# A change to a kernel

A Trainium2 kernel in raw Bass. Each change is traced through the code before it is run; then its result is given, and at the end why.

## The inputs

From the reference program:

~~~python
D_MODEL = 1024
BATCH = 1
SEQ = 256
DEPTH = 2
N_MIXERS = 2
N_POOL_LAYERS = (DEPTH + 1) // 2
N_ATTN_LAYERS = DEPTH // 2
POOL_WINDOWS = (2, 4, 8, 16)
N_POOL_GROUPS = len(POOL_WINDOWS)
POOL_GROUP_DIM = D_MODEL // N_POOL_GROUPS
HEAD_DIM = 64
N_Q_HEADS = D_MODEL // HEAD_DIM
N_KV_HEADS = 4
GQA_GROUP = N_Q_HEADS // N_KV_HEADS
WINDOW = 128
BLOCK = 128
ROPE_THETA = 500000.0
ROT_DIM = HEAD_DIM // 4
D_FF = 2816
LN_EPS = 1e-5
DEEPNORM_ALPHA = (2 * DEPTH) ** 0.25
DEEPNORM_BETA = (8 * DEPTH) ** -0.25
NEG_INF = -1e30
kernel_name = "hybrid_pool_swa_sink_macaron_deepnorm"
_drawn_inputs = setup_inputs
def setup_inputs(seed: int = 0) -> dict:
    key = jax.random.key(seed)
    ks = jax.random.split(key, 16)
    f32 = jnp.float32
    D, F = D_MODEL, D_FF
    QKV = (N_Q_HEADS + 2 * N_KV_HEADS) * HEAD_DIM
    x = jax.random.normal(ks[0], (BATCH, SEQ, D), f32)
    offs = jax.random.randint(ks[1], (BATCH, 1), 0, 1024, dtype=jnp.int32)
    positions = jnp.arange(SEQ, dtype=jnp.int32)[None, :] + offs
    ln_g = 1.0 + 0.02 * jax.random.normal(ks[2], (DEPTH, 3, D), f32)
    ln_b = 0.02 * jax.random.normal(ks[3], (DEPTH, 3, D), f32)
    ffn_w_gate = jax.random.normal(ks[4], (DEPTH, 2, D, F), f32) * D ** -0.5
    ffn_w_up = jax.random.normal(ks[5], (DEPTH, 2, D, F), f32) * D ** -0.5
    ffn_w_down = jax.random.normal(ks[6], (DEPTH, 2, F, D), f32) * (F ** -0.5 * DEEPNORM_BETA)
    pool_w = jax.random.normal(ks[7], (N_POOL_LAYERS, N_POOL_GROUPS, POOL_GROUP_DIM, POOL_GROUP_DIM), f32) * (POOL_GROUP_DIM ** -0.5 * DEEPNORM_BETA)
    pool_b = 0.01 * jax.random.normal(ks[8], (N_POOL_LAYERS, D), f32)
    pool_scale = 1.0 + 0.1 * jax.random.normal(ks[9], (N_POOL_LAYERS, D), f32)
    attn_w_qkv = jax.random.normal(ks[10], (N_ATTN_LAYERS, D, QKV), f32) * D ** -0.5
    attn_b_qkv = 0.01 * jax.random.normal(ks[11], (N_ATTN_LAYERS, QKV), f32)
    attn_sinks = 0.5 * jax.random.normal(ks[12], (N_ATTN_LAYERS, N_Q_HEADS), f32)
    attn_w_o = jax.random.normal(ks[13], (N_ATTN_LAYERS, N_Q_HEADS * HEAD_DIM, D), f32) * ((N_Q_HEADS * HEAD_DIM) ** -0.5 * DEEPNORM_BETA)
    attn_b_o = 0.01 * jax.random.normal(ks[14], (N_ATTN_LAYERS, D), f32)
    return {"x": x, "positions": positions, "ln_g": ln_g, "ln_b": ln_b,
            "ffn_w_gate": ffn_w_gate, "ffn_w_up": ffn_w_up, "ffn_w_down": ffn_w_down,
            "pool_w": pool_w, "pool_b": pool_b, "pool_scale": pool_scale,
            "attn_w_qkv": attn_w_qkv, "attn_b_qkv": attn_b_qkv, "attn_sinks": attn_sinks,
            "attn_w_o": attn_w_o, "attn_b_o": attn_b_o}
def setup_inputs(seed=0):
    import zlib
    import numpy as np
    out = dict(_drawn_inputs(seed))
    spreads = {}
    factors = {'pool_b': 8.0, 'attn_b_qkv': 8.0, 'attn_sinks': 8.0, 'attn_b_o': 8.0}
    for name, (base, spread) in spreads.items():
        noise = np.random.default_rng([zlib.crc32(name.encode()), seed]).standard_normal(out[name].shape)
        drawn = base * np.exp(spread * noise) if base else spread * noise
        out[name] = __import__('jax').numpy.asarray(drawn.astype(out[name].dtype))
    for name, factor in factors.items():
        out[name] = (out[name] * factor).astype(out[name].dtype)
    return out
~~~

## The kernel

This version passes the check below. Parts that the changes do not touch are left out, as marked.

~~~python
import math
from contextlib import ExitStack
import numpy as np
import concourse.bass as bass
from concourse import mybir
P = 128
D = 1024
S = 256
F = 2816
KT = D // P
TT = S // P
UNITS = F // P
FFNS = 4
HD = 64
NQ = 16
NKV = 4
ROT = 16
HALF = ROT // 2
THETA = 500000.0
WINDOWS = (2, 4, 8, 16)
GC = D // len(WINDOWS)
ALPHA = 4.0 ** 0.25
EPS = 1e-5
SCALE = HD ** -0.5
NEG = -1e30
LAST = 3
QKV_UNITS = 6
POOL_UNITS = 2
WO_UNITS = 8
RAW_UNITS = 2
DIRECT = (0, 1, UNITS - 1)
WIDE = UNITS - len(DIRECT)
G0 = [0, UNITS, 2 * UNITS, 3 * UNITS + QKV_UNITS]
D0 = [0, UNITS + POOL_UNITS, 2 * UNITS + POOL_UNITS, 3 * UNITS + POOL_UNITS + WO_UNITS]
G_QKV = 3 * UNITS
D_POOL = UNITS
D_WO = 3 * UNITS + POOL_UNITS
X0 = [g - RAW_UNITS for g in G0]
X_QKV = G_QKV - RAW_UNITS
EXTRA = 2
G_SLOTS = 3
D_SLOTS = 4
T_EVENT = {1: 1, 2: 2, 3: 3, 4: 4}
FFN_NORM = [0, 2, 3, 5]
FFN_EVENT = [0, 1, 2, 4]
QKV_EVENT = 3
def trunk_kernel(nc, x, positions, ln_g, ln_b, w_gate, w_up, w_down, pool_w, pool_b, pool_scale,
# ... lines 48 to 51 left out
    ALU = mybir.AluOpType
    ACT = mybir.ActivationFunctionType
    AX = mybir.AxisListType
    with ExitStack() as ctx:
        def sb(name, shape, dt=f32):
            return ctx.enter_context(nc.sbuf_tensor(name, shape, dt))
        def sem(name):
            return ctx.enter_context(nc.semaphore(name))
        raw_g = sb("raw_g", [P, 2, 2, 2048])
        raw_d = sb("raw_d", [P, 2, 2, 1024])
        g_hi = sb("g_hi", [P, G_SLOTS, 2048], f32r)
        g_lo = sb("g_lo", [P, G_SLOTS, 2048], f32r)
        d_hi = sb("d_hi", [P, D_SLOTS, 1024], f32r)
        d_lo = sb("d_lo", [P, D_SLOTS, 1024], f32r)
        xT = sb("xT", [P, KT, 2, S], f32r)
        xT_hi, xT_lo = xT[:, :, 0, :], xT[:, :, 1, :]
        hT_hi = sb("hT_hi", [P, D_SLOTS, S], f32r)
        hT_lo = sb("hT_lo", [P, D_SLOTS, S], f32r)
        xn = sb("xn", [P, TT, D])
        q_sb = sb("q_sb", [P, TT, 512])
        kx = sb("kx", [P, 1024 + 256 + P])
        gu = sb("gu", [P, 2, 2, S])
        hf_sink = sb("hf_sink", [P, 4 * (P + 1)])
        hf = hf_sink[:, 0:2 * S].rearrange("p (a s) -> p a s", a=2)
        gb = sb("gb", [P, 2, D])
        aux = sb("aux", [P, 1536])
        cst = sb("cst", [P, 4, P])
        stats = sb("stats", [P, 2, 6])
        mv = sb("mv", [P, 2, 2])
        rstd = sb("rstd", [P, 2, 2])
        mhalf = sb("mhalf", [P, 1])
        pos_i = sb("pos_i", [P, TT], i32)
        ang = sb("ang", [P, 8, TT, HALF])
        invf = sb("invf", [P, HALF])
        rot = sb("rot", [P, TT, 3, HALF])
        sinkb = sb("sinkb", [P, NQ])
        sm = sb("sm", [P, 2, 6, 4])
        vd = sb("vd", [P, TT, NKV, HD])
        qT = sb("qT", [P, KT, S])
        kT = sb("kT", [P, NKV, S])
        band = qT[:, :, :].rearrange("p k s -> p (k s)")[:, 0:4 * 384].rearrange("p (g c) -> p g c", g=4)
        xf = qT[:, :, :].rearrange("p k s -> p (k s)").rearrange("p (t k s) -> p t k s", t=TT, k=KT)
        uT = [v.rearrange("p (k s) -> p k s", k=KT) for v in (q_sb[:, :, :].rearrange("p t c -> p (t c)"), kT[:, :, :].rearrange("p g s -> p (g s)"))]
        pool_s = q_sb[:, :, :].rearrange("p t c -> p (t c)")
        pool_bs = kT[:, :, :].rearrange("p g s -> p (g s)")
        kd = kx[:, 0:1024].rearrange("p (t g e d) -> p t g e d", t=TT, g=NKV, e=2)
        sc = [gu[:, :, :, :].rearrange("p u a s -> p (u a s)")[:, 0:4 * (P + 1)].rearrange("p (h j) -> p h j", h=4),
              hf_sink[:, :].rearrange("p (h j) -> p h j", h=4)]
        pT0 = kx[:, 0:512].rearrange("p (h q) -> p h q", h=4)
        pT1 = gb[:, 1, :].rearrange("p (b h q) -> p b h q", b=2, h=4)
        ps = ctx.enter_context(nc.psum_tensor("ps", [P, 8, 512], f32))
        ACC = [[ps[:, 2 * t + h, :] for h in range(2)] for t in range(TT)]
        WORK = 4
        g_in = [sem("g_in0"), sem("g_in1")]
        unit0_in = [sem("unit0_gate_in"), sem("unit0_up_in"), sem("unit0_down_in")]
        d_in = [sem("d_in0"), sem("d_in1")]
        g_hi_done = sem("g_hi_done")
        g_lo_done = sem("g_lo_done")
        d_hi_done = sem("d_hi_done")
        d_lo_done = sem("d_lo_done")
        d_scaled = sem("pool_weights_scaled")
        bias_done = sem("pool_bias_done")
        g_used = sem("g_used")
        d_used = sem("d_used")
        low_done = sem("gate_up_low_read")
        gu_done = sem("gate_up_read")
        silu_done = sem("silu_done")
        hf_done = sem("hf_done")
        h_hi_done = sem("h_hi_done")
        h_lo_done = sem("h_lo_done")
        acc_done = sem("acc_done")
        stat_done = sem("stat_done")
        cen_done = sem("cen_done")
        rstd_done = sem("rstd_done")
        xn_done = sem("xn_done")
        tr_done = sem("tr_done")
        xf_lo_done = sem("xf_lo_done")
        xf_up_done = sem("xf_up_done")
        x_hi_done = sem("x_hi_done")
        x_lo_done = sem("x_lo_done")
        res_done = sem("res_done")
        u_done = sem("u_done")
        u_sb = sem("u_sb")
        x_in = [sem("x_in0"), sem("x_in1")]
        small_in = sem("small_in")
        band_in = sem("band_in")
        scale_in = sem("ln_scale_in")
        offset_in = sem("ln_offset_in")
        aux_in = sem("aux_in")
        b_o_in = sem("b_o_in")
        tokens_done = sem("gate_up_tokens_done")
        hT_ps = sem("hT_ps")
        ident_in = sem("ident_in")
        cst_in = sem("cst_in")
        consts = sem("consts")
        sink_in = sem("sink_in")
        ang_done = sem("ang_done")
        sin_done = sem("sin_done")
        order = sem("dve_order")
# ... lines 151 to 169 left out
        WO_AT = ((), (), (2, 3), (), (4, 5), (6,), (7,), ())
        TASKS = [(g, n) for g in range(NKV) for n in range(TT)]
        def ln_scale(n):
            return aux[:, 0:D] if n == 1 else gb[:, 0, :]
        def ln_offset(n):
            return kx[:, 0:D] if n == 1 else aux[:, 0:D] if n == 4 else gb[:, 1, :]
        def d_count(E):
            return E - (POOL_UNITS if E > D_POOL else 0)
        def pool_raw(j):
            return raw_d[:, (D_POOL // 2) % 2, j, :]
        def after(eng, s, value):
            if not isinstance(value, int) or value > 0:
                eng.wait_ge(s, value)
        def raw_unit(G, half):
            c = raw_g[:, (G // 2) % 2, half, :].rearrange("p (k f) -> p k f", k=KT)
            return c[:, :, (G % 2) * P:(G % 2 + 1) * P]
        def raw_qkv(G, half):
            return raw_g[:, (G // 2) % 2, G % 2, half * 1024:(half + 1) * 1024].rearrange("p (k f) -> p k f", k=KT)
        def g_slot(f, u):
            if f is None:
                return (0, EXTRA, 1, 0, 1, 0)[u]
            if f > 0 and u == 1:
                return EXTRA
            return (u == 0) * (f > 1) if f > 0 and u < 2 else (u - 1) % 2 if f == 1 else u % 2
        def next_splits(f, u, it):
            if 1 <= u < UNITS - 2:
                return [(f, u + 2, it)]
            if f in (1, 2) and u == UNITS - 2:
                return [next_first(f, 0)]
            return []
        def next_first(f, u):
            return (f + 1 if f != 2 else None, u)
        def hT_bank():
            return ACC[0][0].rearrange("p (u s) -> p u s", u=2)
        def tokens_bank(t):
            return ps[:, WORK + 2 + t, :].rearrange("p (u m f) -> p u m f", u=2, m=2)
        def g_half(buf, slot, half):
            return buf[:, slot, half * 1024:(half + 1) * 1024].rearrange("p (k f) -> p k f", k=KT)
        def split_unit(f, u):
            return (X_QKV + u, G_QKV + u, raw_qkv) if f is None else (X0[f] + u, G0[f] + u, raw_unit)
        def unit_bank(u, m):
            return ps[:, WORK + 2 * (u % 2) + m, :]
        def x_bank(e, t, q):
            return ps[:, WORK + 2 * t + q, :] if e == QKV_EVENT else ACC[t][q]
        two_banks = ps[:, WORK:WORK + 2, :].rearrange("p b (h j) -> p (b h) j", h=2)
        rtmp = kx[:, 1024:1280].rearrange("p (a h j) -> p a h j", a=2, h=8)
# ... lines 216 to 218 left out
        def _(sp):
# ... lines 220 to 225 left out
            def load_gate_up(f, c, it=0):
                C = G0[f] // 2 + c
                if f == 0 and c == 2:
                    sp.wait_ge(g_used, RAW_UNITS)
                elif f > 0 or c > 2:
                    sp.wait_ge(g_lo_done, 2 * (X0[f] + 2 * c - 2) + 8 * it)
                dst = raw_g[:, C % 2, :, :].rearrange("p m (k f) -> p m k f", k=KT)
                for m, w in enumerate((gate_v, up_v)):
                    sp.dma_start(dst[:, m], w[f, :, :, bass.ds(2 * P * c + 4 * P * it, 2 * P)]).then_inc(g_in[C % 2], 16)
            def load_down(f, c, it=0):
                E = D0[f] // 2 + c
                after(sp, d_lo_done, d_count(2 * (E - 1)) + 4 * it)
                if E == D_POOL // 2 + 2:
                    sp.wait_ge(acc_done, 8)
                for m in range(2):
                    sp.dma_start(raw_d[:, E % 2, m, :], down_v[f, :, bass.ds(2 * c + m + 4 * it, 1), :].rearrange("p a d -> p (a d)")).then_inc(d_in[E % 2], 16)
            def load_d(E, srcs):
                after(sp, d_lo_done, d_count(2 * (E - 1)))
                for m, src in enumerate(srcs):
                    dst = raw_d[:, E % 2, m, :]
                    sp.dma_start(dst.rearrange("p (g d) -> p g d", g=4) if len(src.shape) == 3 else dst, src).then_inc(d_in[E % 2], 16)
            first = raw_g[:, 0, :, :].rearrange("p m (k f) -> p m k f", k=KT)
            for t in range(TT):
                sp.dma_start(xn[:, t, :], x[0, t * P:(t + 1) * P, :]).then_inc(x_in[t], 16)
                sp.dma_start(first[:, t, :, 0:P], (gate_v, up_v)[t][0, :, :, 0:P]).then_inc(unit0_in[t], 16)
            for m, w in enumerate((gate_v, up_v)):
# ... lines 252 to 257 left out
            for f in range(FFNS):
# ... lines 259 to 271 left out
                if f == 2:
                    for i, j in enumerate((2, 0, 1)):
                        C = G_QKV // 2 + i
# ... lines 275 to 284 left out
            for t in range(TT):
                for h in range(2):
                    sp.wait_ge(y_done, 2 * t + h + 1)
                    sp.dma_start(out[0, t * P:(t + 1) * P, 512 * h:512 * (h + 1)], xn[:, t, 512 * h:512 * (h + 1)]).then_inc(out_done, 16)
            sp.wait_ge(out_done, 64)
        @block.gpsimd
        def _(gp):
# ... lines 292 to 298 left out
            def load_scale(n):
                gp.dma_start(ln_scale(n), ln_g[n // 3, n % 3:n % 3 + 1, :].to_broadcast([P, D])).then_inc(scale_in, 16)
            def load_offset(n):
                gp.dma_start(ln_offset(n), ln_b[n // 3, n % 3:n % 3 + 1, :].to_broadcast([P, D])).then_inc(offset_in, 16)
            def low_half(f, u, half):
                X, G, src = split_unit(f, u)
                gp.wait_ge(g_hi_done, 2 * X + half + 1)
                gp.wait_ge(g_lo_done, 2 * X + half)
                gp.tensor_tensor(g_half(g_lo, g_slot(f, u), half), src(G, half), g_half(g_hi, g_slot(f, u), half).bitcast(f32),
                                 ALU.subtract).then_inc(g_lo_done, 1)
# ... lines 309 to 331 left out
            gp.wait_ge(aux_in, 32)
            gp.tensor_tensor(pool_bs, pool_bs, pool_s, ALU.mult).then_inc(bias_done, 1)
            gp.wait_ge(bias_done, 1)
            gp.tensor_scalar(pool_bs, pool_bs, 1.0 / ALPHA, None, ALU.mult).then_inc(bias_done, 1)
            gp.wait_ge(bias_done, 2)
            gp.wait_ge(offset_in, 16)
            gp.tensor_tensor(ln_offset(0), ln_offset(0), pool_bs, ALU.add).then_inc(bias_done, 1)
            gp.wait_ge(scale_in, 16)
            load_scale(1)
            load_offset(1)
            gp.wait_ge(d_in[(D_POOL // 2) % 2], 32 * (D_POOL // 4 + 1))
            gp.wait_ge(d_scaled, 1)
            gp.tensor_tensor(pool_raw(1), pool_raw(1), pool_s, ALU.mult).then_inc(d_scaled, 1)
            for n in range(6):
                if n > 0:
# ... lines 347 to 357 left out
                for t in range(TT):
# ... lines 359 to 362 left out
                    elif t == 0 and n in (2, 3):
                        low_half(*next_first(n - 1, 1), 1)
                    gp.wait_ge(stat_done, 2 * n + t + 1)
                    gp.tensor_tensor(rstd[:, t, 1:2], rstd[:, t, 0:1], mhalf[:, :], ALU.pow).then_inc(rstd_done, 1)
        def attention_act(act, g_split, d_split):
            def wo_split(k):
                d_split(D_WO + k)
            def duplicate(t):
                act.wait_ge(qkv_sb, t + 1)
                act.activation(kd[:, t, :, 1, :], kd[:, t, :, 0, :], ACT.Copy).then_inc(dup_done, 1)
            def transposed(c, t):
                act.wait_ge(qkT_ps, 2 * c + t + 1)
                bank = ps[:, (2 if c == 2 else WORK + 2) + t, :].rearrange("p (a s) -> p a s", a=4)
                if c == 0:
                    act.activation(kT[:, :, t * P:(t + 1) * P], bank, ACT.Copy).then_inc(qkT_done, 1)
                else:
                    act.activation(qT[:, 4 * c - 4:4 * c, t * P:(t + 1) * P], bank, ACT.Copy, scale=SCALE).then_inc(qkT_done, 1)
            def diag(i):
                g, n = TASKS[i]
                if n == 1:
                    act.wait_ge(s_done, i + 1)
                    after(act, pT_ps, i - 1)
                    act.activation(sc[i % 2][:, :, 0:P], two_banks[:, :, P:2 * P], ACT.Copy).then_inc(diag_done, 1)
            def exps(i):
                act.wait_ge(m_done, i + 1)
                for h in range(4):
                    ins = act.activation(sc[i % 2][:, h, :], sc[i % 2][:, h, :], ACT.Exp, bias=sm[:, i % 2, 1, h:h + 1],
                                         accum_out=sm[:, i % 2, 3, h:h + 1])
                ins.then_inc(e_done, 1)
            def pT_copy(i):
                if TASKS[i][1] == 0:
                    act.wait_ge(pT_ps, i + 1)
                    act.activation(pT0[:, :, :], ps[:, WORK + 2, :].rearrange("p (h q) -> p h q", h=4), ACT.Copy).then_inc(pT_a, 1)
            def o_hi(i):
                g, n = TASKS[i]
                act.wait_ge(oT_ps, i + 1)
                act.activation(xT_hi[:, 2 * g:2 * g + 2, n * P:(n + 1) * P], ps[:, WORK + 3, 0:2 * P].rearrange("p (a q) -> p a q", a=2),
                               ACT.Copy).then_inc(oT_hi_done, 1)
# ... lines 401 to 405 left out
            wo_split(1)
            g_split(None, 4)
            transposed(0, 0)
            transposed(0, 1)
            transposed(1, 0)
            g_split(None, 5)
            act.activation(sm[:, 0, 5, 0:1], mhalf[:, :], ACT.Exp)
            transposed(1, 1)
# ... lines 414 to 440 left out
        def _(act):
            def g_split(f, u, it=0, halves=(0, 1)):
                X, G, src = split_unit(f, u)
                if halves[0] == 0:
                    act.wait_ge(g_in[(G // 2) % 2], 32 * (G // 4 + 1) + 32 * it)
                    if f is None:
                        after(act, g_used, G_QKV + (-1, 0, 0, 1, 3, 4)[u])
                    elif f == 0:
                        after(act, g_used, 0 if u < 4 else G - 1 + 4 * it)
                    else:
                        after(act, g_used, G0[f] + (-1, 0, 0, 2)[u] if u < 4 else G - 1 + 4 * it)
                for half in halves:
                    act.activation(g_half(g_hi, g_slot(f, u), half), src(G, half), ACT.Copy).then_inc(g_hi_done, 1)
            def d_split(E, it=0):
                if E == 0:
                    act.wait_ge(unit0_in[2], 16)
                else:
                    act.wait_ge(d_in[(E // 2) % 2], 32 * (E // 4 + 1) + 32 * it)
                after(act, d_used, E - D_SLOTS + 1 + 4 * it)
                act.activation(d_hi[:, E % D_SLOTS, :], raw_d[:, (E // 2) % 2, E % 2, :], ACT.Copy).then_inc(d_hi_done, 1)
            def silu_of(f, u, it=0):
                if u in DIRECT:
                    act.wait_ge(g_used, G0[f] + u + 1)
                    gate = unit_bank(u, 0)[:, 0:S]
                else:
                    act.wait_ge(gu_done, WIDE * f + u - RAW_UNITS + 1 + 4 * it)
                    gate = gu[:, u % 2, 0, :]
                act.activation(gu[:, u % 2, 0, :], gate, ACT.Silu).then_inc(silu_done, 1)
            def low_of(f, u, it=0):
                act.wait_ge(g_used, G0[f] + u + 1 + 4 * it)
                both = ps[:, WORK + 2 * (u % 2):WORK + 2 * (u % 2) + 2, :]
                act.activation(gu[:, u % 2, :, :], both[:, :, S:2 * S], ACT.Copy).then_inc(low_done, 1)
            def h_hi_of(f, u, it=0):
                act.wait_ge(hf_done, UNITS * f + u + 1 + 4 * it)
                act.activation(hT_hi[:, (D0[f] + u) % D_SLOTS, :], hf[:, u % 2, :], ACT.Copy).then_inc(h_hi_done, 1)
            def unit(f, u, it=0):
                ahead = next_splits(f, u, it)
                if u not in DIRECT:
                    low_of(f, u, it)
                    for a in ahead[0:1]:
                        g_split(*a, halves=(0,))
                    silu_of(f, u, it)
                    for a in ahead[0:1]:
                        g_split(*a, halves=(1,))
                else:
                    silu_of(f, u, it)
                    for a in ahead[0:1]:
                        g_split(*a)
                h_hi_of(f, u, it)
                if f == 0 and u == 0:
                    g_split(0, RAW_UNITS)
                if u + 1 < UNITS:
                    d_split(D0[f] + u + 1, it)
                if f == 0 and u == UNITS - 2:
                    g_split(1, 0)
                if f < 3 and u == UNITS - 1:
                    g_split(*next_first(f, 1))
            def silu_tokens(f, t):
                act.wait_ge(*((tokens_done, f) if t == 0 else (g_used, G0[f] + 2)))
                act.activation(gu[:, t, 0, :].rearrange("p (u f) -> p u f", u=2), tokens_bank(t)[:, :, 0, :], ACT.Silu).then_inc(silu_done, 1)
            def first_units(f):
                d_split(D0[f])
                d_split(D0[f] + 1)
                silu_tokens(f, 1)
                g_split(f, 3, halves=(0,))
                act.wait_ge(hT_ps, 2 * f)
                slot = D0[f] % D_SLOTS
                act.activation(hT_hi[:, slot:slot + 2, :], hT_bank(), ACT.Copy).then_inc(h_hi_done, 2)
                g_split(f, 3, halves=(1,))
                d_split(D0[f] + 2)
            def channel_major(e, between=None):
                for t in range(TT):
                    if e == 0:
                        act.wait_ge(tr_done, 2 * t + 2)
                        act.activation(xf[:, t, 4:8, :], x_bank(0, t, 1).rearrange("p (k s) -> p k s", k=4), ACT.Copy).then_inc(xf_up_done, 1)
                    for q in range(2):
                        if e == 0 and q == 0:
                            act.wait_ge(xf_lo_done, t + 1)
                        act.wait_ge(tr_done, 4 * e + 2 * t + q + 1)
                        act.activation(xT_hi[:, 4 * q:4 * q + 4, t * P:(t + 1) * P], x_bank(e, t, q).rearrange("p (k s) -> p k s", k=4),
                                       ACT.Copy).then_inc(x_hi_done, 1)
                    if t == 0 and between:
                        between()
            def enter(f):
                def between():
                    g_split(f, RAW_UNITS)
                    silu_tokens(f, 0)
                channel_major(FFN_EVENT[f], between)
            act.dma_start(cst[:, 0, :], masks[0]).then_inc(ident_in, 16)
            act.dma_start(pos_i[:, :], positions[0].rearrange("(t p) -> p t", p=P), allow_slow_non_contiguous=True).then_inc(small_in, 16)
            act.dma_start(sinkb[:, :], sinks[0:1, :].to_broadcast([P, NQ])).then_inc(small_in, 16)
            act.dma_start(cst[:, 1:4, :], masks[1:4].rearrange("m p q -> p m q")).then_inc(cst_in, 16)
            act.wait_ge(consts, 1)
            act.activation(sm[:, 0, 0, 0:1], mhalf[:, :], ACT.Silu)
            channel_major(0)
            for f in range(FFNS):
                if f == 0:
                    d_split(D0[0])
                else:
                    first_units(f)
                for u in range(2 if f > 0 else 0, 4):
                    unit(f, u)
                if f == 0:
                    act.wait_ge(ang_done, 1)
                    act.activation(rot[:, :, 1, :], ang[:, 0], ACT.Sin)
                    act.activation(rot[:, :, 0, :], ang[:, 1], ACT.Sin).then_inc(sin_done, 1)
                with act.Fori(0, (UNITS - 6) // 4) as it:
                    for u in range(4, 8):
                        unit(f, u, it)
                for u in range(UNITS - 2, UNITS):
                    unit(f, u)
                if f == 0:
                    act.wait_ge(d_scaled, POOL_UNITS)
                    for t in range(TT):
                        for c in range(2):
                            act.wait_ge(u_done, 2 * t + c + 1)
                            act.activation(uT[t][:, 4 * c:4 * c + 4, :], ps[:, WORK + 2 * t + c, :].rearrange("p (k s) -> p k s", k=4),
                                           ACT.Copy).then_inc(u_sb, 1)
                    enter(1)
                if f == 1:
                    enter(2)
                if f == 2:
                    channel_major(QKV_EVENT)
                    attention_act(act, g_split, d_split)
                    enter(3)
        def rotary_tables(dve, link):
            dve.wait_ge(small_in, 32)
            dve.wait_ge(consts, 1)
            turn, parts = 2.0 * math.pi, []
            for i in range(4):
                grid = 2.0 ** (9 + 11 * i)
                part = math.floor(turn * grid) / grid if i < 3 else float(np.float32(turn))
                parts.append(part)
                turn -= part
            A = [ang[:, i] for i in range(8)]
            magic = 1.5 * 2.0 ** 23
            link(dve.tensor_copy(ang[:, 7, :, 0], pos_i[:, :]))
            link(dve.tensor_tensor(A[0], ang[:, 7, :, 0:1].to_broadcast([P, TT, HALF]),
                                   invf[:, :].rearrange("p (a j) -> p a j", a=1).to_broadcast([P, TT, HALF]), ALU.mult))
            link(dve.tensor_scalar(A[2], A[0], 1.0 / (2.0 * math.pi), magic, ALU.mult, ALU.add))
            link(dve.tensor_scalar(A[2], A[2], magic, None, ALU.subtract))
            link(dve.tensor_scalar(A[3], A[2], 1.0 / 2048, magic, ALU.mult, ALU.add))
            link(dve.tensor_scalar(A[3], A[3], magic, 2048.0, ALU.subtract, ALU.mult))
            link(dve.tensor_tensor(A[2], A[2], A[3], ALU.subtract))
            for part in parts:
                for digit in (A[3], A[2]):
                    link(dve.scalar_tensor_tensor(A[0], digit, -part, A[0], ALU.mult, ALU.add))
            link(dve.tensor_scalar(A[1], A[0], math.pi / 2, None, ALU.add))
            link(dve.tensor_scalar(A[4], A[1], math.pi, -2.0 * math.pi, ALU.is_gt, ALU.mult))
            link(dve.tensor_tensor(A[1], A[1], A[4], ALU.add))
            top = 3.1415925
            link(dve.tensor_scalar(A[0], A[0], top, -top, ALU.min, ALU.max))
            dve.tensor_scalar(A[1], A[1], top, -top, ALU.min, ALU.max).then_inc(ang_done, 1)
        def attention_dve(dve, link, g_split, d_split, residual_bias):
            def rotate(v, tmp_a, tmp_b, heads, t):
                cos, sin, nsin = (rot[:, t, c, :].rearrange("p (a j) -> p a j", a=1).to_broadcast([P, heads, HALF]) for c in range(3))
                lo, hi = v[:, :, 0:HALF], v[:, :, HALF:ROT]
                dve.tensor_tensor(tmp_a[:, :, 0:HALF], lo, cos, ALU.mult)
                dve.tensor_tensor(tmp_a[:, :, HALF:ROT], hi, cos, ALU.mult)
                dve.tensor_tensor(tmp_b[:, :, 0:HALF], hi, nsin, ALU.mult)
                link(dve.tensor_tensor(tmp_b[:, :, HALF:ROT], lo, sin, ALU.mult))
                return dve.tensor_tensor(v[:, :, 0:ROT], tmp_a, tmp_b, ALU.add)
            def chunk(c, t):
                dve.wait_ge(qkv_done, 2 * c + t + 1)
                src = ps[:, (2 * c + t) % 4, :]
                if c == 0:
                    as_heads = lambda v: v.rearrange("p (g d) -> p g d", g=NKV)
                    dve.tensor_tensor(vd[:, t, :, :], as_heads(src[:, 256:512]), as_heads(aux[:, 1280:1536]), ALU.add)
                    v, heads = kd[:, t, :, 0, :], NKV
                    link(dve.tensor_tensor(v, as_heads(src[:, 0:256]), as_heads(aux[:, 1024:1280]), ALU.add))
                else:
                    lo = 512 * (c - 1)
                    flat, heads = q_sb[:, t, :], 8
                    v = flat.rearrange("p (h d) -> p h d", h=8)
                    if c == 2:
                        dve.wait_ge(qkT_ps, 2 + t + 1)
                    link(dve.tensor_tensor(flat, src, aux[:, lo:lo + 512], ALU.add))
                after(dve, qkv_sb, 2 * c + t)
                tmp = rtmp[:, :, 0:heads, :]
                rotate(v, tmp[:, 0], tmp[:, 1], heads, t).then_inc(qkv_sb, 1)
            def scores(i):
                g, n = TASKS[i]
                s = sc[i % 2]
                if n == 0:
                    dve.wait_ge(s_done, i + 1)
                    after(dve, pT_ps, i - 1)
                    ins = dve.tensor_tensor(s[:, :, 0:P], two_banks[:, :, 0:P], cst[:, 1:2, :].to_broadcast([P, 4, P]), ALU.add)
                else:
                    dve.wait_ge(diag_done, g + 1)
                    ins = dve.copy_predicated(s[:, :, 0:P], cst[:, 2:3, :].bitcast(i32).to_broadcast([P, 4, P]), two_banks[:, :, 0:P])
                ins.then_inc(s_sb, 1)
            def maxima(i):
                s = sc[i % 2]
                dve.wait_ge(s_sb, i + 1)
                dve.wait_ge(sink_in, i + 1)
                dve.tensor_reduce(sm[:, i % 2, 1, :], s[:, :, :], axis=AX.X, op=ALU.max, negate=True).then_inc(m_done, 1)
            def probabilities(i):
                st = sm[:, i % 2]
                dve.wait_ge(e_done, i + 1)
                link(dve.reciprocal(st[:, 0, :], st[:, 3, :]))
                dve.tensor_tensor(sc[i % 2][:, :, 0:P], sc[i % 2][:, :, 0:P], st[:, 0, :].rearrange("p (h a) -> p h a", a=1).to_broadcast([P, 4, P]), ALU.mult).then_inc(p_done, 1)
            def pT_masked(i):
                if TASKS[i][1] == 1:
                    dve.wait_ge(pT_ps, i + 1)
                    src = ps[:, WORK + 2, :].rearrange("p (h q) -> p h q", h=4)
                    dve.tensor_tensor(pT1[:, 1], src, cst[:, 3:4, :].to_broadcast([P, 4, P]), ALU.mult)
                    dve.tensor_tensor(pT1[:, 0], src, prevT[:, :, :].to_broadcast([P, 4, P]), ALU.mult).then_inc(pT_v, 1)
            def o_lo(i):
                g, n = TASKS[i]
                dve.wait_ge(oT_hi_done, i + 1)
                at = slice(2 * g, 2 * g + 2), slice(n * P, (n + 1) * P)
                dve.tensor_tensor(xT_lo[:, at[0], at[1]], ps[:, WORK + 3, 0:2 * P].rearrange("p (a q) -> p a q", a=2),
                                  xT_hi[:, at[0], at[1]].bitcast(f32), ALU.subtract).then_inc(oT_lo_done, 1)
            dve.wait_ge(sin_done, 1)
            link(dve.tensor_scalar(rot[:, :, 2, :], rot[:, :, 1, :], -1.0, None, ALU.mult))
            dve.wait_ge(aux_in, 48)
            dve.wait_ge(cst_in, 16)
            dve.wait_ge(x_lo_done, 4 * QKV_EVENT + 4)
            link(dve.tensor_scalar(prevT[:, 0, :], cst[:, 3, :], -1.0, 1.0, ALU.mult, ALU.add))
            chunk(0, 0)
            g_split(None, 2)
            chunk(0, 1)
            g_split(None, 3)
            d_split(D_WO)
            d_split(D_WO + 1)
            g_split(None, 4)
            dve.wait_ge(b_o_in, 16)
            chunk(1, 0)
            residual_bias(0, gb[:, 0, :])
            chunk(1, 1)
            g_split(None, 5, halves=(0,))
            scores(0)
            maxima(0)
# ... lines 674 to 706 left out
        def _(dve):
            count = [0]
            def note(ins):
                count[0] += 1
                ins.then_inc(order, 1)
                return count[0]
            def link(ins):
                dve.wait_ge(order, note(ins))
            def g_split(f, u, it=0, halves=(0, 1)):
                X, G, src = split_unit(f, u)
                for half in halves:
                    dve.wait_ge(g_hi_done, 2 * X + half + 1 + 8 * it)
                    dve.tensor_tensor(g_half(g_lo, g_slot(f, u), half), src(G, half), g_half(g_hi, g_slot(f, u), half).bitcast(f32), ALU.subtract).then_inc(g_lo_done, 1)
            def d_split(E, it=0):
                dve.wait_ge(d_hi_done, d_count(E) + 1 + 4 * it)
                dve.tensor_tensor(d_lo[:, E % D_SLOTS, :], raw_d[:, (E // 2) % 2, E % 2, :], d_hi[:, E % D_SLOTS, :].bitcast(f32), ALU.subtract).then_inc(d_lo_done, 1)
            def gate_up_sum(f, u, it=0):
                dve.wait_ge(low_done, WIDE * f + u - RAW_UNITS + 1 + 4 * it)
                both = ps[:, WORK + 2 * (u % 2):WORK + 2 * (u % 2) + 2, :]
                dve.tensor_tensor(gu[:, u % 2, :, :], both[:, :, 0:S], gu[:, u % 2, :, :], ALU.add).then_inc(gu_done, 1)
            def h_of(f, u, it=0):
                dve.wait_ge(silu_done, UNITS * f + u + 1 + 4 * it)
                up = unit_bank(u, 1)[:, 0:S] if u in DIRECT else gu[:, u % 2, 1, :]
                dve.tensor_tensor(hf[:, u % 2, :], gu[:, u % 2, 0, :], up, ALU.mult).then_inc(hf_done, 1)
            def h_lo_of(f, u, it=0):
                dve.wait_ge(h_hi_done, UNITS * f + u + 1 + 4 * it)
                slot = (D0[f] + u) % D_SLOTS
                dve.tensor_tensor(hT_lo[:, slot, :], hf[:, u % 2, :], hT_hi[:, slot, :].bitcast(f32), ALU.subtract).then_inc(h_lo_done, 1)
            def unit(f, u, it=0):
                ahead = next_splits(f, u, it)
                if u not in DIRECT:
                    gate_up_sum(f, u, it)
                    for a in ahead[0:1]:
                        g_split(*a, halves=(0,))
                    h_of(f, u, it)
                    for a in ahead[0:1]:
                        g_split(*a, halves=(1,))
                else:
                    h_of(f, u, it)
                    for a in ahead[0:1]:
                        g_split(*a)
                h_lo_of(f, u, it)
                if f == 0 and u == 0:
                    g_split(0, RAW_UNITS)
                if u + 1 < UNITS:
                    d_split(D0[f] + u + 1, it)
                if f == 0 and u == UNITS - 2:
                    g_split(1, 0, halves=(0,))
                if u == UNITS - 1:
                    if f == 0:
                        g_split(1, 0, halves=(1,))
                    elif f < 3:
                        g_split(*next_first(f, 1), halves=(0,))
            def h_tokens(f, t):
                dve.wait_ge(silu_done, UNITS * f + t + 1)
                dve.tensor_tensor(hf[:, t, :].rearrange("p (u f) -> p u f", u=2), gu[:, t, 0, :].rearrange("p (u f) -> p u f", u=2),
                                  tokens_bank(t)[:, :, 1, :], ALU.mult).then_inc(hf_done, 1)
            def first_units(f):
                d_split(D0[f])
                h_tokens(f, 1)
                d_split(D0[f] + 1)
                g_split(f, 3, halves=(0,))
                dve.wait_ge(h_hi_done, UNITS * f + 2)
                slot = D0[f] % D_SLOTS
                dve.tensor_tensor(hT_lo[:, slot:slot + 2, :], hT_bank(), hT_hi[:, slot:slot + 2, :].bitcast(f32), ALU.subtract).then_inc(h_lo_done, 2)
                g_split(f, 3, halves=(1,))
                d_split(D0[f] + 2)
            def enter(f):
                e = FFN_EVENT[f]
                layer_norm(e, between=lambda: x_lo(e, 0))
                x_lo(e, 1)
                h_tokens(f, 0)
                g_split(f, RAW_UNITS)
            HALVES = [slice(512 * h, 512 * (h + 1)) for h in range(2)]
            def residual_sum(n, t, h):
                coef = (1.0 if n in (1, 4) else 0.5) / ALPHA
                dve.wait_ge(acc_done, 4 * n + 2 * t + h + 1)
                if n == 4:
                    dve.wait_ge(res_done, t + 1)
                link(dve.scalar_tensor_tensor(xn[:, t, HALVES[h]], ACC[t][h], coef, xn[:, t, HALVES[h]], ALU.mult, ALU.add))
            def variance(n, t):
                for h in range(2):
                    residual_sum(n, t, h)
                    last = dve.bn_stats(stats[:, h, :], xn[:, t, HALVES[h]])
                    if h == 0:
                        note(last)
                link(last)
                link(dve.bn_aggr(mv[:, t, :], stats[:, :, :].rearrange("p a b -> p (a b)")))
                dve.tensor_scalar(rstd[:, t, 0:1], mv[:, t, 1:2], EPS / ALPHA ** 2, None, ALU.add).then_inc(stat_done, 1)
            def centre(n, t):
                if t == 0:
                    dve.wait_ge(scale_in, 16 * (n + 1))
                for h in range(2):
                    dve.scalar_tensor_tensor(xn[:, t, HALVES[h]], xn[:, t, HALVES[h]], mv[:, t, 0:1], ln_scale(n)[:, HALVES[h]],
                                             ALU.subtract, ALU.mult).then_inc(cen_done, 1)
            def scale(n, t):
                if t == 0:
                    if n == 0:
                        dve.wait_ge(bias_done, 3)
                    else:
                        dve.wait_ge(offset_in, 16 * (n + 1))
                dve.wait_ge(rstd_done, 2 * n + t + 1)
                for h in range(2):
                    dve.wait_ge(cen_done, 4 * n + 2 * t + h + 1)
                    dve.scalar_tensor_tensor(xn[:, t, HALVES[h]], xn[:, t, HALVES[h]], rstd[:, t, 1:2], ln_offset(n)[:, HALVES[h]],
                                             ALU.mult, ALU.add).then_inc(xn_done if n < 5 else y_done, 1)
            def layer_norm(n, between=None):
                for t in range(TT):
                    variance(n, t)
                    if t == 1 and between:
                        between()
                    centre(n, t)
                    scale(n, t)
            def x_lo(e, t):
                for q in range(2):
                    dve.wait_ge(x_hi_done, 4 * e + 2 * t + q + 1)
                    at = slice(4 * q, 4 * q + 4), slice(t * P, (t + 1) * P)
                    dve.tensor_tensor(xT_lo[:, at[0], at[1]], x_bank(e, t, q).rearrange("p (k s) -> p k s", k=4), xT_hi[:, at[0], at[1]].bitcast(f32),
                                      ALU.subtract).then_inc(x_lo_done, 1)
            def residual_bias(t, bias):
                dve.scalar_tensor_tensor(xn[:, t, :], bias, 1.0 / ALPHA, xn[:, t, :], ALU.mult, ALU.add).then_inc(res_done, 1)
            for t in range(TT):
                dve.wait_ge(tr_done, 2 * t + 1)
                dve.tensor_copy(xf[:, t, 0:4, :], x_bank(0, t, 0).rearrange("p (k s) -> p k s", k=4)).then_inc(xf_lo_done, 1)
            for t in range(TT):
                x_lo(0, t)
            for f in range(FFNS):
                if f == 0:
                    d_split(D0[0])
                else:
                    first_units(f)
                for u in range(2 if f > 0 else 0, 4):
                    unit(f, u)
                    if f == 0 and u == 2:
                        rotary_tables(dve, link)
                with dve.Fori(0, (UNITS - 6) // 4) as it:
                    for u in range(4, 8):
                        unit(f, u, it)
                if f == 0:
                    dve.wait_ge(aux_in, 32)
                    dve.wait_ge(d_in[(D_POOL // 2) % 2], 32 * (D_POOL // 4 + 1))
                    dve.tensor_tensor(pool_raw(0), pool_raw(0), pool_s, ALU.mult).then_inc(d_scaled, 1)
                unit(f, UNITS - 2)
                unit(f, UNITS - 1)
# ... lines 851 to 855 left out
                elif f == 2:
                    layer_norm(3, between=lambda: x_lo(QKV_EVENT, 0))
                    x_lo(QKV_EVENT, 1)
                    attention_dve(dve, link, g_split, d_split, residual_bias)
                    enter(3)
                else:
                    layer_norm(5)
        def pool_pe(pe):
            def means(t, src, columns, first, last):
                for k in range(KT):
                    if k % 4 == 0 and t == src:
                        pe.wait_ge(xn_done, 2 * t + k // 4 + 1)
                    out_ = ps[:, WORK + 2 * t + k // 4, (k % 4) * P:(k % 4 + 1) * P]
                    ins = pe.matmul(out_, xn[:, src, k * P:(k + 1) * P], band[:, k // 2, columns:columns + P],
                                    start=first and k % 4 == 0, stop=last and k % 4 == 3)
                    if t == 0 and k == 0:
                        ins.then_inc(d_used, 1)
                    elif last and k % 4 == 3:
                        ins.then_inc(u_done, 1)
            def maps(t):
                if t == 0:
                    pe.wait_ge(d_scaled, POOL_UNITS)
                for g in range(len(WINDOWS)):
                    if g % 2 == 0:
                        pe.wait_ge(u_sb, 2 * t + g // 2 + 1)
                    for j in range(2):
                        ins = pe.matmul(ACC[t][g // 2][:, (g % 2) * GC:(g % 2 + 1) * GC], uT[t][:, 2 * g + j, :],
                                        pool_raw(j)[:, g * GC:(g + 1) * GC], start=j == 0, stop=j == 1)
                    if g % 2 == 1:
# ... lines 885 to 892 left out
        def attention_pe(pe, three, down, transposes):
            ident = cst[:, 0, :]
            e = QKV_EVENT
            def qkv(c, half, t, used=False, part=None, d_counted=False):
                X, slot = X_QKV + 2 * c + half, g_slot(None, 2 * c + half)
                bank = ps[:, (2 * c + t) % 4, :]
                tok = slice(t * P, (t + 1) * P)
                if part != 1:
                    if c == 0:
                        pe.wait_ge(x_hi_done, 4 * e + 2 * t + half + 1)
                    if c == 2 and half == 0:
                        pe.wait_ge(qkv_sb, t + 1)
                    for j in range(4):
                        if t == 0 and j % 2 == 0:
                            pe.wait_ge(g_lo_done, 2 * X + j // 2 + 1)
                        w_hi, w_lo = (b[:, slot, 512 * j:512 * (j + 1)] for b in (g_hi, g_lo))
                        k = 4 * half + j
                        ins = pe.matmul(bank, xT_hi[:, k, tok], w_hi, start=k == 0, stop=False)
                        if j == 0 and (used or d_counted):
                            ins.then_inc(d_used if d_counted else g_used, 1)
                        pe.matmul(bank, xT_hi[:, k, tok], w_lo, start=False, stop=False)
# ... lines 914 to 947 left out
            def probs_T(i):
                if i == 0:
                    pe.wait_ge(qkT_done, 3)
                pe.wait_ge(p_done, i + 1)
                for h in range(4):
                    last = pe.transpose(ps[:, WORK + 2, P * h:P * (h + 1)], sc[i % 2][:, h, 0:P], ident)
                last.then_inc(pT_ps, 1)
# ... lines 955 to 968 left out
            def wo(k, ts=(0, 1), hs=(0, 1)):
                if ts[0] == 0:
                    pe.wait_ge(oT_lo_done, 2 * (k // 2) + (2 if ts[-1] == 1 else 1))
                    if k == 0:
                        pe.wait_ge(qkT_done, 6)
                else:
                    pe.wait_ge(oT_lo_done, 2 * (k // 2) + 2)
                down(D_WO + k, xT_hi[:, k, :], xT_lo[:, k, :], ts, k == 0, k == WO_UNITS - 1, hs=hs)
# ... lines 977 to 1029 left out
        def _(pe):
            ident = cst[:, 0, :]
            def three(out_, l_hi, l_lo, r_hi, r_lo, start, stop):
                pe.matmul(out_, l_hi, r_hi, start=start, stop=False)
                pe.matmul(out_, l_hi, r_lo, start=False, stop=False)
                return pe.matmul(out_, l_lo, r_hi, start=False, stop=stop)
            def gate_up_raw(t):
                if t == 0:
                    pe.wait_ge(unit0_in[0], 16)
                for k in range(KT):
                    if k % 4 == 0:
                        pe.wait_ge((xf_lo_done, xf_up_done)[k // 4], t + 1)
                    pe.matmul(unit_bank(0, 0)[:, t * P:(t + 1) * P], raw_unit(0, 0)[:, k, :], xf[:, t, k, :], start=k == 0, stop=k == KT - 1)
# ... lines 1043 to 1071 left out
            def h_transposes(f, t):
                pe.wait_ge(hf_done, UNITS * f + t + 1)
                for u in range(2):
                    last = pe.transpose(hT_bank()[:, u, t * P:(t + 1) * P], hf[:, t, u * P:(u + 1) * P], ident)
                last.then_inc(hT_ps, 1)
# ... lines 1077 to 1106 left out
            def ffn_down(f, u, ts=(0, 1), it=0, hs=(0, 1)):
                if ts[0] == 0:
                    pe.wait_ge(h_lo_done, UNITS * f + u + 1 + 4 * it)
                if u == 0:
                    pe.wait_ge(x_lo_done, 4 * FFN_EVENT[f] + 4)
                E = D0[f] + u
                final = u == UNITS - 1
                down(E, hT_hi[:, E % D_SLOTS, :], hT_lo[:, E % D_SLOTS, :], ts, u == 0, final, it, hs)
            def transposes(e, t, used=0):
                for q in range(2):
                    pe.wait_ge(*((xn_done, 4 * e + 2 * t + q + 1) if e > 0 else (x_in[t], 16)))
                    for k in range(4 * q, 4 * q + 4):
                        last = pe.transpose(x_bank(e, t, q)[:, (k % 4) * P:(k % 4 + 1) * P], xn[:, t, k * P:(k + 1) * P], ident)
                        if k == 0 and used:
                            last.then_inc(d_used, used)
                    last.then_inc(tr_done, 1)
# ... lines 1123 to 1167 left out
_INS = ["x", "positions", "ln_g", "ln_b", "ffn_w_gate", "ffn_w_up", "ffn_w_down", "pool_w", "pool_b", "pool_scale",
        "attn_w_qkv", "attn_b_qkv", "attn_sinks", "attn_w_o", "attn_b_o"]
def pool_bands():
    full = np.zeros((4, S, S), np.float64)
    for g, win in enumerate(WINDOWS):
        for s in range(S):
            lo = max(s + 1 - win, 0)
            full[g, lo:s + 1, s] = 1.0 / (s + 1 - lo)
            full[g, s, s] -= 1.0
    return np.concatenate([full[:, :P, :], full[:, P:, P:]], axis=2).astype(np.float32)
def attention_masks():
    q, j = np.arange(P)[:, None], np.arange(P)[None, :]
    eye = (q == j)
    return np.stack([eye, (j > q) * NEG, j > q, j >= q]).astype(np.float32)
def kernel(**inputs):
# ... lines 1183 to 1187 left out
    for name, a in named:
        a = np.ascontiguousarray(a)
        arrays[f"in_{name}"] = a
        args.append(nc.dram_tensor(f"in_{name}", a.shape, mybir.dt.from_np(a.dtype), kind="ExternalInput").ap())
    args.append(nc.dram_tensor("out_y", (1, S, D), mybir.dt.float32, kind="ExternalOutput").ap())
# ... lines 1193 to 1196 left out
~~~

## The check

Each version is built for the chip and then run in the instruction-level simulator with its race detector on. The run must end, and the outputs must be finite and agree with the reference within bounds. A version can fail by a data race, a semaphore race, a deadlock, NaN or inf, wrong values, a read of memory that it has not written, or a refusal by the build. The simulator fills memory that was never written with NaN and refuses most reads of bytes that still belong to an earlier tile. The race detector takes semaphore waits and drains, with what follows from them, as order. Queue order serves between TensorE's matmuls and transposes, except in the row-tile case below; on another engine it does not order a compute instruction's write after an earlier compute instruction's read, whatever the distance. It also counts as data races, when nothing orders them, two engines on one PSUM bank and 32-partition quadrant, reads included; two matmuls from different row tiles of one tiling mode into one bank and quadrant; and two Pool instructions in which different Q7 cores both read or both write the same 16 partitions, the cores being counted from each operand's start partition. A wait on an engine's compute instruction covers its earlier compute instructions. Most reads of SBUF or PSUM bytes last written under another tensor's name are refused, padding included.

## Change 1, to the kernel above

~~~diff
--- before.py
+++ after.py
@@ -77,6 +77,7 @@
         aux = sb("aux", [P, 1536])
         cst = sb("cst", [P, 4, P])
         stats = sb("stats", [P, 2, 6])
+        sums = sb("sums", [P, 2])
         mv = sb("mv", [P, 2, 2])
         rstd = sb("rstd", [P, 2, 2])
         mhalf = sb("mhalf", [P, 1])
@@ -92,6 +93,8 @@
         band = qT[:, :, :].rearrange("p k s -> p (k s)")[:, 0:4 * 384].rearrange("p (g c) -> p g c", g=4)
         xf = qT[:, :, :].rearrange("p k s -> p (k s)").rearrange("p (t k s) -> p t k s", t=TT, k=KT)
         uT = [v.rearrange("p (k s) -> p k s", k=KT) for v in (q_sb[:, :, :].rearrange("p t c -> p (t c)"), kT[:, :, :].rearrange("p g s -> p (g s)"))]
+        centred = q_sb[:, :, :].rearrange("p t c -> p (t c)")
+        squares_out = gu[:, :, :, :].rearrange("p u a s -> p (u a s)")
         pool_s = q_sb[:, :, :].rearrange("p t c -> p (t c)")
         pool_bs = kT[:, :, :].rearrange("p g s -> p (g s)")
         kd = kx[:, 0:1024].rearrange("p (t g e d) -> p t g e d", t=TT, g=NKV, e=2)
@@ -120,6 +123,8 @@
         h_hi_done = sem("h_hi_done")
         h_lo_done = sem("h_lo_done")
         acc_done = sem("acc_done")
+        mean_done = sem("mean_done")
+        var_done = sem("var_done")
         stat_done = sem("stat_done")
         cen_done = sem("cen_done")
         rstd_done = sem("rstd_done")
@@ -508,7 +513,13 @@
                 act.activation(hT_hi[:, slot:slot + 2, :], hT_bank(), ACT.Copy).then_inc(h_hi_done, 2)
                 g_split(f, 3, halves=(1,))
                 d_split(D0[f] + 2)
+            def squares(n):
+                act.wait_ge(mean_done, n + 1)
+                act.activation(squares_out, xn[:, 0, :], ACT.Square, bias=mv[:, 0, 1:2], scale=1.0 / 32,
+                               accum_out=rstd[:, 0, 0:1]).then_inc(var_done, 1)
             def channel_major(e, between=None):
+                if e > 0:
+                    squares(e)
                 for t in range(TT):
                     if e == 0:
                         act.wait_ge(tr_done, 2 * t + 2)
@@ -550,6 +561,7 @@
                 for u in range(UNITS - 2, UNITS):
                     unit(f, u)
                 if f == 0:
+                    squares(0)
                     act.wait_ge(d_scaled, POOL_UNITS)
                     for t in range(TT):
                         for c in range(2):
@@ -563,6 +575,8 @@
                     channel_major(QKV_EVENT)
                     attention_act(act, g_split, d_split)
                     enter(3)
+                if f == 3:
+                    squares(5)
         def rotary_tables(dve, link):
             dve.wait_ge(small_in, 32)
             dve.wait_ge(consts, 1)
@@ -783,21 +797,30 @@
                 dve.wait_ge(acc_done, 4 * n + 2 * t + h + 1)
                 if n == 4:
                     dve.wait_ge(res_done, t + 1)
-                link(dve.scalar_tensor_tensor(xn[:, t, HALVES[h]], ACC[t][h], coef, xn[:, t, HALVES[h]], ALU.mult, ALU.add))
+                total = {"accum_out": sums[:, h:h + 1]} if t == 0 else {}
+                link(dve.scalar_tensor_tensor(xn[:, t, HALVES[h]], ACC[t][h], coef, xn[:, t, HALVES[h]], ALU.mult, ALU.add, **total))
+            def mean(n):
+                for h in range(2):
+                    residual_sum(n, 0, h)
+                dve.tensor_scalar(mv[:, 0, 1:2], sums[:, 0:1], sums[:, 1:2], -1.0 / (32 * D), ALU.add, ALU.mult).then_inc(mean_done, 1)
+                link(dve.tensor_scalar(mv[:, 0, 0:1], sums[:, 0:1], sums[:, 1:2], 1.0 / D, ALU.add, ALU.mult))
+            def half_stats(n, h):
+                residual_sum(n, 1, h)
+                link(dve.bn_stats(stats[:, h, :], xn[:, 1, HALVES[h]]))
             def variance(n, t):
-                for h in range(2):
-                    residual_sum(n, t, h)
-                    last = dve.bn_stats(stats[:, h, :], xn[:, t, HALVES[h]])
-                    if h == 0:
-                        note(last)
-                link(last)
-                link(dve.bn_aggr(mv[:, t, :], stats[:, :, :].rearrange("p a b -> p (a b)")))
-                dve.tensor_scalar(rstd[:, t, 0:1], mv[:, t, 1:2], EPS / ALPHA ** 2, None, ALU.add).then_inc(stat_done, 1)
+                if t == 0:
+                    dve.wait_ge(var_done, n + 1)
+                    var = rstd[:, 0, 0:1]
+                else:
+                    link(dve.bn_aggr(mv[:, 1, :], stats[:, :, :].rearrange("p a b -> p (a b)")))
+                    var = mv[:, 1, 1:2]
+                dve.tensor_scalar(rstd[:, t, 0:1], var, EPS / ALPHA ** 2, None, ALU.add).then_inc(stat_done, 1)
             def centre(n, t):
                 if t == 0:
                     dve.wait_ge(scale_in, 16 * (n + 1))
                 for h in range(2):
-                    dve.scalar_tensor_tensor(xn[:, t, HALVES[h]], xn[:, t, HALVES[h]], mv[:, t, 0:1], ln_scale(n)[:, HALVES[h]],
+                    out_ = centred[:, HALVES[h]] if t == 0 else xn[:, t, HALVES[h]]
+                    dve.scalar_tensor_tensor(out_, xn[:, t, HALVES[h]], mv[:, t, 0:1], ln_scale(n)[:, HALVES[h]],
                                              ALU.subtract, ALU.mult).then_inc(cen_done, 1)
             def scale(n, t):
                 if t == 0:
@@ -808,15 +831,23 @@
                 dve.wait_ge(rstd_done, 2 * n + t + 1)
                 for h in range(2):
                     dve.wait_ge(cen_done, 4 * n + 2 * t + h + 1)
-                    dve.scalar_tensor_tensor(xn[:, t, HALVES[h]], xn[:, t, HALVES[h]], rstd[:, t, 1:2], ln_offset(n)[:, HALVES[h]],
+                    in_ = centred[:, HALVES[h]] if t == 0 else xn[:, t, HALVES[h]]
+                    dve.scalar_tensor_tensor(xn[:, t, HALVES[h]], in_, rstd[:, t, 1:2], ln_offset(n)[:, HALVES[h]],
                                              ALU.mult, ALU.add).then_inc(xn_done if n < 5 else y_done, 1)
             def layer_norm(n, between=None):
-                for t in range(TT):
-                    variance(n, t)
-                    if t == 1 and between:
-                        between()
-                    centre(n, t)
-                    scale(n, t)
+                mean(n)
+                centre(n, 0)
+                variance(n, 0)
+                if n != 1:
+                    half_stats(n, 0)
+                scale(n, 0)
+                for h in range(n != 1, 2):
+                    half_stats(n, h)
+                variance(n, 1)
+                if between:
+                    between()
+                centre(n, 1)
+                scale(n, 1)
             def x_lo(e, t):
                 for q in range(2):
                     dve.wait_ge(x_hi_done, 4 * e + 2 * t + q + 1)
~~~

### Trace

**Step 1, the hunks in order.**
- New SBUF `sums` [P, 2].
- Views: `centred` is all 1024 columns of `q_sb`; `squares_out` is all 1024 columns of `gu`.
- Semaphores `mean_done` and `var_done`.
- ACT: `squares(n)` reads `xn[:, 0, :]` and `mv[:, 0, 1:2]`, writes `gu` and accumulates into `rstd[:, 0, 0:1]`. `channel_major(e)` calls it for e > 0.
- ACT calls `squares(0)` before `act.wait_ge(d_scaled, POOL_UNITS)`, and `squares(5)` after f = 3.
- DVE: `residual_sum` accumulates sums for t = 0. `mean` and `half_stats` are new, and `variance` changes.
- DVE: `centre(n, 0)` writes `centred` instead of `xn`, and `scale(n, 0)` reads it.
- `layer_norm` is reordered: mean, centre 0, variance 0, possibly one half of t = 1, scale 0, the rest of t = 1.

**Step 2, arithmetic.** Square sees `x/32 + mv[:, 0, 1:2]`, where the bias is -(s0+s1)/(32·1024) = -mean/32. Each square is (x-mean)²/1024, so 1024 of them add up to the population variance, as `bn_aggr` gives for t = 1. The epsilon is added afterwards for both tokens. `mv[:, 0, 0:1]` is (s0+s1)/1024, the mean. The values agree.

**Step 3, operands.** `sums[:, 0:1]` serves as tensor input and `sums[:, 1:2]` as pointer scalar, both fp32 in SBUF at partition 0. The Square takes a [P,1] bias and an accumulator output, which the Trainium skill's ScalarE page allows. `squares_out` has 2·2·256 = 1024 columns, the width of `xn[:, 0, :]`. `centred` has 2·512 = 1024 columns. `sums` holds 8 bytes per partition.

**Step 4, semaphore counts.** `mean_done` rises once per n, in the order 0 to 5. ACT calls are squares(0), then `enter(1)` with e = 1, `enter(2)` with e = 2, `channel_major(3)`, `enter(3)` with e = 4, and squares(5). The waits are 1, 2, 3, 4, 5, 6. `var_done` takes the same values. DVE waits for `var_done` n+1 only after it has issued the mean, and ACT reaches `squares(0)` after its last unit without needing LN output. No cycle appears.
`cen_done` keeps its values 4n+1, 4n+2 for t = 0 and 4n+3, 4n+4 for t = 1. `stat_done` and `rstd_done` keep the order t = 0, t = 1.

**Step 5, `xn`, `mv`, `rstd`.** Can `scale(n, 0)` overwrite `xn[:, 0]` while ACT squares it? DVE waits `var_done` in `variance(n, 0)` first, so this closes. Can `mean(n+1)` overwrite `mv[:, 0, 1:2]` while ACT reads it? That same wait closes it. `rstd[:, 0, 0:1]` was last read by Pool at n-1. DVE waited on that `rstd_done` in `scale`, and ACT follows through `mean_done`. `sums` is read by `mean`, whose second instruction is linked, before the next accumulation.

**Step 6, `gu`.** The last unit's `gu` is read by DVE in `h_of`, and `mean` comes after it on DVE behind linked waits. ACT waits on `mean_done`, which covers it. `sc[0]` also lies in `gu`. Its attention reads precede the wo matmuls whose `acc_done` 17 and 18 DVE waits on in `mean(4)`. Parts of the attention code are left out, but the printed chain p_done → `probs_T` → output → `wo` supports this.

**Step 7, `q_sb` at n = 0.** `pool_s` is the same 1024 columns. Who reads it?
- Pool, early: `gp.tensor_tensor(pool_bs, pool_bs, pool_s, ALU.mult)`.
- DVE: `dve.tensor_tensor(pool_raw(0), pool_raw(0), pool_s, ALU.mult).then_inc(d_scaled, 1)`, before unit 20.
- Pool: `gp.wait_ge(d_scaled, 1)`, then `gp.tensor_tensor(pool_raw(1), pool_raw(1), pool_s, ALU.mult).then_inc(d_scaled, 1)`. This reading ends at `d_scaled` = 2.

In the kernel before, the next writer was ACT's `uT[0]`, behind `act.wait_ge(d_scaled, POOL_UNITS)` with value 2. Now `centre(0, 0)` on DVE writes `centred` earlier.

DVE's waits between its own scaling and that write are those of units 20 and 21 (`low_done`, `silu_done`, `h_hi_done`, `d_hi_done`, `g_hi_done`), `acc_done` 1 and 2, `order`, and `scale_in` 16. Does any of them follow Pool's second multiply?
- `scale_in` 16 comes from the first scale load. Pool itself waits for it before the multiply, so it says nothing about the multiply.
- `acc_done` 1 and 2 come from PE's final down of unit 21. The printed `ffn_down` waits on `h_lo_done` and `x_lo_done`. PE's wait on `d_scaled` is in `maps(0)`, behind the means, which need `xn_done`. `down` is left out.
- ACT's wait on `d_scaled` now comes after `squares(0)`, and DVE has not waited on `var_done` by `centre(0, 0)` in any case.
- SP's `load_down` for E = 13 waits on `acc_done` 8, which is later.
- `bias_done` 3 and `rstd_done` 1 are waited on only in `scale(0, 0)`, after the write.

**Step 8, DVE's own read of `pool_s`.** Does the multiply on DVE collide with the later `centred` write? The linked `residual_sum` waits on `order`, and a wait on an engine's compute instruction covers its earlier compute instructions. That pair closes. The Pool pair does not: `d_scaled` 1 orders Pool after DVE's multiply, not DVE after Pool's. Lines 851 to 855 are left out; the printed `layer_norm` has no such wait.

**Step 9, `q_sb` at other n.** After n = 0, ACT writes `uT[0]` columns 0:512 behind `u_done` 1, which rests on `xn_done` 1, the scale that read `centred` half 0. Half 1 likewise rests on `xn_done` 2. At n = 1, PE's reads of `uT[0]` end with `acc_done` 5 and 6, awaited by `mean(1)`. At n = 4, PE's query transposes precede `acc_done` 17. These close.

**Step 10, PSUM banks.** `half_stats` reads ACC[1] while PE may transpose token 0 into ACC[0] or write the means into WORK banks. Token 1 transposes wait for `xn_done` of token 1, after both ACC[1] reads. These are different banks, so this closes.

**Step 11, weighing.** One fault stands: at n = 0 DVE writes `q_sb` through `centred` with no printed wait reaching Pool's second read of `pool_s`. In time the Pool multiply may well finish during units 20 and 21, so values could come out right, but between Pool and DVE the race detector takes only waits and drains as order. The forecast is a data race on `q_sb`. The residual doubt is a hidden wait in the omitted lines.

Verdict before the run: it fails with a data race (chance of passing: 14 in 100).

### Result

The version failed with a data race.

~~~text
RaceCondition: Single-core race (core 0)
WRITE(q_sb) without proper synchronization with prior op READ(q_sb) which is Pool instruction #25, but this WRITE is only synchronized with Pool instructions through #13.
Prior Instruction I-470 :  PL TensorTensor wait:S[pool_weights_scaled]>=1 out=[dt.float32@raw_d_set+3072:[[4096, 128], [1, 1024]]] in=[dt.float32@raw_d_set+3072:[[4096, 128], [1, 1024]], dt.float32@q_sb_set:[[1024, 128], [1, 1024]]] op=AluOpType.mult  update:S[pool_weights_scaled]++1
Current Instruction I-1598 : DVE TensorScalarPtr wait:S[ln_scale_in]>=16 out=[dt.float32@q_sb_set:[[1024, 128], [1, 512]]] in=[dt.float32@xn_set:[[2048, 128], [1, 512]], dt.float32@mv_set:[[4, 128], [1, 1]], dt.float32@gb_set:[[2048, 128], [1, 512]]] op0=AluOpType.subtract reverse0=False op1=AluOpType.mult reverse1=False apply_transpose=False is_tensor_scalar_addr=False is_scalar_tensor_tensor=True is_tensor_tensor_scan=False negate_second_output=False  update:S[cen_done]++1
~~~

## Trying a fix

Step 7 found this fault. I-470 is Pool's `pool_raw(1)` multiply, instruction #25, reading `q_sb`; I-1598 is `centre(0, 0)` writing `centred` after `scale_in` 16, with Pool known only through #13. DVE must wait for `d_scaled` 2 before that first write.

~~~diff
--- before.py
+++ after.py
@@ -819,4 +819,6 @@
                 if t == 0:
                     dve.wait_ge(scale_in, 16 * (n + 1))
+                    if n == 0:
+                        dve.wait_ge(d_scaled, POOL_UNITS)
                 for h in range(2):
                     out_ = centred[:, HALVES[h]] if t == 0 else xn[:, t, HALVES[h]]
~~~

Pool's second multiply raises `d_scaled` to 2, so the new wait orders both halves of `centred` at n = 0 after its read. Pool's printed waits before that multiply need DMAs, its own `bias_done` and DVE's earlier scaling, none of them a result of `centre(0, 0)`, so no deadlock is expected. The later writes to `q_sb` that step 9 names rest on its waits. The remaining risk is a second race in the reordered norm or against a left-out Pool load. Chance of passing: 87 in 100.

The patched version passed the check.

The run confirms that the wait on `d_scaled` 2 orders the `centred` writes at n = 0 and that no further fault shows; the patched version was not run on a chip. The patch cures the fault. It gives up the overlap of Pool's second multiply with `centre(0, 0)` and with the DVE instructions between it and the wait on `rstd_done` 1 in `scale(0, 0)`. The same wait at the end of `mean`, for n = 0, would also serve.

## Why change 1 failed

The deciding rule is the stated check's: semaphore waits and drains, with what follows from them, are order. A wait on a count that lets a reader start orders nothing after its read; a wait must rest on the read's completion, by its own increment or by one that follows from it. In the kernel before, centring wrote `xn` in place, and the printed next writer of these bytes, ACT's `uT[0]` copy, stood behind `act.wait_ge(d_scaled, POOL_UNITS)`.

On a chip the engines synchronise only through semaphores, by the Trainium skill's architecture page, so the hazard is real: a late Pool multiply would scale pool weights by centred activations. Whether it would be that late is not run.

The trace in hindsight. The forecast was right, and steps 7 and 8 decided it. Step 7 named the readers of `pool_s` and showed that no printed wait of DVE before the `centred` write follows Pool's second multiply; step 8 showed that `d_scaled` 1 gives order in one direction only. Step 6 rests partly on left-out attention lines. Step 7 leaves `down` unseen and step 8 lines 851 to 855; the result settles that no hidden wait ordered this pair. The patched version leaves the other changed accesses of steps 5, 6, 9 and 10 as they were, and the simulator finds no fault in them.

To carry over. When a change sends an intermediate result into a buffer that has other names, list every engine's last read under each name and find a wait of the writer that covers that read's completion, directly or through other waits; a semaphore value that only lets the reader start does not serve.
